# A change to a kernel

A Trainium2 kernel in raw Bass. Each change is traced through the code before it is run; then its result is given, and at the end why.

## The inputs

From the reference program:

~~~python
D_MODEL = 2048
BATCH = 1
SEQ = 256
DEPTH = 1
DEC_BATCH = 8
DEC_SEQ = 4
PAST_LEN = 2048
PAGE_SIZE = 128
D_MIX = D_MODEL
D_MLSTM = D_MIX // 2
N_HEADS = 4
HEAD_DIM = D_MLSTM // N_HEADS
D_CONV = D_MIX - D_MLSTM
CONV_WIDTH = 31
D_FF = 5632
CHUNK = 64
EPS = 1e-6
FFN_RES = 0.5
D_IN = 4 * D_MLSTM + 2 * D_CONV + 2 * N_HEADS
kernel_name = "hymba_mlstm_conformerconv_macaron_step"
_drawn_inputs = setup_inputs
def setup_inputs(seed: int = 0) -> dict:
    key = jax.random.key(seed)
    ks = iter(jax.random.split(key, 40))
    nrm = lambda shape, s: jax.random.normal(next(ks), shape, jnp.float32) * s
    gain = lambda shape: 1.0 + nrm(shape, 0.05)
    Lr = DEPTH
    b_f = jnp.broadcast_to(jnp.linspace(3.0, 6.0, N_HEADS, dtype=jnp.float32), (Lr, N_HEADS)) + nrm((Lr, N_HEADS), 0.01)
    return {
        "x_prompt": nrm((BATCH, SEQ, D_MODEL), 1.0),
        "x_sample": nrm((DEC_BATCH, DEC_SEQ, D_MODEL), 1.0),
        "state_mlstm_C": nrm((Lr, DEC_BATCH, N_HEADS, HEAD_DIM, HEAD_DIM), 0.1),
        "state_mlstm_n": nrm((Lr, DEC_BATCH, N_HEADS, HEAD_DIM), 0.1),
        "state_mlstm_m": nrm((Lr, DEC_BATCH, N_HEADS), 1.0),
        "state_conv": nrm((Lr, DEC_BATCH, CONV_WIDTH - 1, D_CONV), 0.5),
        "g_ffn1_pre": gain((Lr, D_MODEL)),
        "w_ffn1_gate": nrm((Lr, D_MODEL, D_FF), D_MODEL ** -0.5),
        "w_ffn1_up": nrm((Lr, D_MODEL, D_FF), D_MODEL ** -0.5),
        "w_ffn1_down": nrm((Lr, D_FF, D_MODEL), D_FF ** -0.5),
        "g_ffn1_post": gain((Lr, D_MODEL)),
        "g_mix_pre": gain((Lr, D_MODEL)),
        "w_in": nrm((Lr, D_MODEL, D_IN), D_MODEL ** -0.5),
        "b_igate": nrm((Lr, N_HEADS), 0.1),
        "b_fgate": b_f,
        "w_dw": nrm((Lr, CONV_WIDTH, D_CONV), CONV_WIDTH ** -0.5),
        "b_dw": nrm((Lr, D_CONV), 0.02),
        "g_conv_ln": gain((Lr, D_CONV)),
        "b_conv_ln": nrm((Lr, D_CONV), 0.02),
        "w_out": nrm((Lr, D_MIX, D_MODEL), D_MIX ** -0.5),
        "g_mix_post": gain((Lr, D_MODEL)),
        "g_ffn2_pre": gain((Lr, D_MODEL)),
        "w_ffn2_gate": nrm((Lr, D_MODEL, D_FF), D_MODEL ** -0.5),
        "w_ffn2_up": nrm((Lr, D_MODEL, D_FF), D_MODEL ** -0.5),
        "w_ffn2_down": nrm((Lr, D_FF, D_MODEL), D_FF ** -0.5),
        "g_ffn2_post": gain((Lr, D_MODEL)),
    }
def setup_inputs(seed=0):
    import zlib
    import numpy as np
    out = dict(_drawn_inputs(seed))
    spreads = {}
    factors = {'b_dw': 3.473, 'b_conv_ln': 7.614, 'g_ffn2_post': 3.455}
    for name, (base, spread) in spreads.items():
        noise = np.random.default_rng([zlib.crc32(name.encode()), seed]).standard_normal(out[name].shape)
        drawn = base * np.exp(spread * noise) if base else spread * noise
        out[name] = __import__('jax').numpy.asarray(drawn.astype(out[name].dtype))
    for name, factor in factors.items():
        out[name] = (out[name] * factor).astype(out[name].dtype)
    return out
~~~

## The kernel

This version passes the check below. Parts that the changes do not touch are left out, as marked.

~~~python
from contextlib import ExitStack
import concourse.bass as bass
import concourse.mybir as mybir
import numpy as np
F32 = mybir.dt.float32
F32R = mybir.dt.float32r
ALU = mybir.AluOpType
ACT = mybir.ActivationFunctionType
AX_X = mybir.AxisListType.X
P = 128
D_MODEL = 2048
D_FF = 5632
SEQ = 256
NB, NT = 8, 4
NS = NB * NT
TOK = SEQ + NS
H, DH = 4, 256
DC = DH // P
D_MLSTM = H * DH
D_CONV = D_MODEL - D_MLSTM
# ... lines 21 to 24 left out
CC = D_CONV // P
# ... lines 26 to 52 left out
V_BDW = V_TAP + CC * TAPS
V_GLN = V_BDW + CC
V_BLN = V_GLN + CC
VEC = V_BLN + CC
R_BM, R_EM, R_GK, R_WI, ROWS = 0, TOK, 2 * TOK, 3 * TOK, 3 * TOK + NS
HI_AT, LO_AT = 64, 96
PADT = 1 + SEQ + NB * (1 + NT)
UP_W = HIST + SEQ + NB * (HIST + NT)
DEC_AT = HIST + SEQ
DEC_W = HIST + NT
NEW_C = UP_W - SEQ
MIX = H * HEAD_TILES * XC // CH
CONV_AT = (0, 20, 44, 68)
KEYS_AT = (8, 32, 56, 80)
GATE_O_AT = (28, 52, 76, 92)
TAP_PAIRS = (4, 3, 3, 4)
# ... lines 69 to 75 stand in the diff
    for h in range(H):
        for n, kind in enumerate(("a0", "b0", "a1", "b1")):
            kinds[CONV_AT[h] // 2 + n] = (h, kind)
        for n, kind in enumerate(("k0", "k1", "v0", "v1", "q0", "q1")):
            kinds[KEYS_AT[h] // 2 + n] = (h, kind)
        for n, kind in enumerate(("o0", "o1")):
            kinds[GATE_O_AT[h] // 2 + n] = (h, kind)
    return kinds
TILE_KINDS = tile_kinds()
def tile_of(h, kind):
# ... lines 86 to 90 left out
def dve_splits(g, i=None):
    if HEAD_P + MIX_FROM + LOOK <= g < HEAD_P + MIX + 8:
        return g - HEAD_P - LOOK in DVE_LO
# ... lines 94 to 100 left out
class Chain:
    def __init__(self, eng, sem):
        self.eng, self.sem, self.base, self.k, self.i, self.per = eng, sem, 0, 0, None, 0
    def link(self, ins):
        ins.then_inc(self.sem, 1)
        self.k += 1
        self.eng.wait_ge(self.sem, at(self.base + self.k, self.per, self.i))
    def enter(self, i, per):
        self.base, self.k, self.i, self.per = self.base + self.k, 0, i, per
    def leave(self, times):
        assert self.k == self.per, (self.k, self.per)
        self.base, self.k, self.i, self.per = self.base + self.per * times, 0, None, 0
def hybrid_layer_kernel(nc, stream, x_in, vecs, gate_vec, c_in, n_in, conv_in,
                        y_out, cp_out, np_out, cs_out, ns_out, m_out, conv_out):
    with ExitStack() as ctx:
        def sb(name, shape, dt=F32):
            return ctx.enter_context(nc.sbuf_tensor(name, shape, dt))
        def sem(name):
            return ctx.enter_context(nc.semaphore(name))
# ... lines 120 to 125 left out
        ones = sb("ones", [P, P])
        ident = sb("ident", [P, P])
# ... lines 128 to 136 left out
        scr = sb("scr", [P, 7, TOK])
        arena = [-(-nc.sbuf_base // 32) * 32]
        pad_bytes = -(-4 * PADT // 32) * 32
        def place(name, shape, dt=F32, where=None):
            t = nc.alloc_sbuf_tensor_at(name, shape, dt, offset=where if where is not None else arena[0])
            if where is None:
                arena[0] += -(-4 * int(np.prod(shape[1:])) // 32) * 32
            return t
        xl = place("xl", [P, XC, TOK], F32R)
        mix_at = arena[0]
        hh = place("hh", [P, FF_HALVES[0], TOK], F32R)
        hl = place("hl", [P, FF_HALVES[0], TOK], F32R)
        y_at = arena[0]
        y = place("y", [P, XC, TOK])
        y_end = arena[0]
        assert arena[0] <= nc.sbuf_usable_end, arena
        arena[0] = mix_at
        mh = place("mh", [P, D_MLSTM // P, TOK], F32R)
        ml = place("ml", [P, D_MLSTM // P, TOK], F32R)
        qkvo = place("qkvo", [P, 4, DC, TOK])
        yc = place("yc", [P, CC, TOK])
        c_at = arena[0]
        C = place("C", [P, NB, DC, DH])
        lfb = place("lfb", [H, PADT], F32, c_at)
        lfm = place("lfm", [H, PADT], F32, c_at + pad_bytes)
        igp = place("igp", [H, PADT], F32, c_at + 2 * pad_bytes)
        one = place("one", [H, PADT], F32, c_at + 3 * pad_bytes)
        mrun = place("mrun", [H, PADT], F32, c_at + 4 * pad_bytes)
        cpr = place("cpr", [P, DC, DH])
        rows_at = arena[0]
        rows = place("rows", [H, ROWS])
        rows2 = place("rows2", [P, ROWS], F32R, rows_at)
        bc = place("bc", [P, ROWS])
        vtok = place("vtok", [P, 2, DH])
        ktg = place("ktg", [P, 2, DH])
        k4 = place("k4", [P, DH], F32R)
        v4 = place("v4", [P, DH], F32R)
        vs = place("vs", [P, DH])
        wt = place("wt", [P, SEQ + P + NS])
        st = place("st", [P, SEQ + P + NS])
        col = place("col", [P, 6, H])
        qw = place("qw", [P, DC, 2, NS])
        assert arena[0] <= y_end, (arena, y_end)
        arena[0] = y_end
        gt = place("gt", [H, 5, TOK], F32, arena[0])
        rows_hi = place("rows_hi", [H, ROWS], F32R, arena[0])
        vm = place("vm", [P, NB, DH], F32R)
        upad_at = arena[0]
        upad = place("upad", [P, 2, UP_W])
        prod_at = arena[0]
        prod = place("prod", [P, NT, NB, TAPS])
        lnb = place("lnb", [P, 7, TOK], F32, upad_at)
        assert upad_at + 4 * 7 * TOK <= arena[0]
        mask4 = place("mask4", [P, 4, NB], F32, prod_at)
        n0 = place("n0", [P, H, DC, NB])
        nns = place("nns", [P, H, DC, NB])
        nnp = place("nnp", [P, H, DC])
        nred = place("nred", [P, DC, NB])
        ntmp = place("ntmp", [P, DC, NB])
        mask = place("mask", [P, NB])
        qwn = place("qwn", [P, DC, NS])
        pick = place("pick", [P, H], F32R)
        gv = place("gv", [H, 2 + NB])
        mout = place("mout", [H, 1 + NB])
        assert arena[0] <= nc.sbuf_usable_end, (arena, nc.sbuf_usable_end)
        rowc = ssq[0:H, :]
# ... lines 203 to 206 left out
        psum = ctx.enter_context(nc.psum_tensor("bank", [P, 8, 512], F32))
        bank = [psum[:, i, :] for i in range(8)]
# ... lines 209 to 219 left out
        sq_ready, ssq_added, ssq_clear = sem("sq_ready"), sem("ssq_added"), sem("ssq_clear")
        xsq_ready, xsq_sum, t_ready = sem("xsq_ready"), sem("xsq_sum"), sem("t_ready")
        norm_sum, norm_sd = sem("norm_sum"), sem("norm_sd")
        norm_fac, norm_row, rstd_ready, rpost_ready = (sem("norm_fac"), sem("norm_row"), sem("rstd_ready"),
                                                       sem("rpost_ready"))
        y_scaled, y_new, y_pool, pool_t = sem("y_scaled"), sem("y_new"), sem("y_pool"), sem("pool_t")
        sig_ready, gated, h_f32, h_hi, h_ready = (sem("sig_ready"), sem("gated"), sem("h_f32"),
                                                  sem("h_hi"), sem("h_ready"))
        dve_chain, pool_chain = sem("dve_chain"), sem("pool_chain")
# ... lines 229 to 235 stand in the diff
        tap_chain, red_ready, prod_ready = sem("tap_chain"), sem("red_ready"), sem("prod_ready")
        conv_done, ysum_added = sem("conv_done"), sem("ysum_added")
        w_exp, w_ready, wz_ready, mask_ready = sem("w_exp"), sem("w_ready"), sem("wz_ready"), sem("mask_ready")
        tr_done, dec_hi, dec_lo, vm_ready, tr_evicted = (sem("tr_done"), sem("dec_hi"), sem("dec_lo"),
                                                         sem("vm_ready"), sem("tr_evicted"))
        kv4_ready = sem("kv4_ready")
        qw_ready, den_ready = sem("qw_ready"), sem("den_ready")
        qc_done, qc_evicted, cu_done, cu_evicted = (sem("qc_done"), sem("qc_evicted"), sem("cu_done"),
                                                    sem("cu_evicted"))
# ... lines 245 to 251 left out
        ln_sum, ln_cent, ln_sq, ln_pair, ln_sqsum = (sem("ln_sum"), sem("ln_cent"), sem("ln_sq"), sem("ln_pair"),
                                                     sem("ln_sqsum"))
# ... lines 254 to 271 left out
        def four(ap):
            return ap.unsqueeze(2).broadcast_to([P, DC, P // NS, NS])
        g_f, g_az, g_e, g_arg, g_wi = (gt[:, k, :] for k in range(5))
        def conv_a(h, j):
            return scr[:, j if h == 0 else 0, :]
        def conv_b(h, j):
            return scr[:, 5 + j if h == 0 else 1, :]
        def conv_sig(h, j):
            return scr[:, 2 + j if h == 0 else 2, :]
# ... lines 281 to 317 left out
        def _(pe):
# ... lines 319 to 375 left out
            def keep_warm(n, out=bank[3]):
                for _ in range(n):
                    pe.matmul(out[:, 0:P], ones[:, :], ones[:, :], start=True, stop=True)
            def feature_sums():
                pe.matmul(bank[4][:, 0:TOK], ones[:, :], y[:, 0, :], start=True, stop=True).then_inc(norm_sum, 1)
            def token_sums(src, first, last):
                for c, lo in enumerate(BLOCKS):
                    mm = pe.matmul(bank[4][:, c:c + 1], src[:, lo:lo + P], ones[:, 0:1],
                                   start=first and c == 0, stop=last, skip_group_check=True)
                if last:
                    mm.then_inc(norm_sum, 1)
            def post_norm(stage, banks):
# ... lines 388 to 393 left out
                for b in banks:
                    for c, (lo, n) in enumerate(((0, P), (P, P), (2 * P, NS))):
                        mm = pe.matmul(bank[b][:, lo:lo + n], nfac[:, c:c + 1].broadcast_to([P, P]),
                                       ident[:, P - n:P], start=True, stop=True)
                    mm.then_inc(norm_row, 1)
# ... lines 399 to 440 left out
            post_norm(0, (4,))
            keep_warm(6)
            project_first(GATE_T, GATE_P, XC)
            def broadcast_rows(h):
                if h == 0:
                    pe.wait_ge(args_ready, 1)
                    pe.wait_ge(rows_ready, 5)
                    pe.wait_ge(tile_evicted, tile_of(0, "k1") + 1)
                else:
# ... lines 450 to 461 stand in the diff
                        pe.matmul(bank[7][:, 4 * t:4 * t + 4], rowc[:, t * P:(t + 1) * P], I4, start=True, stop=True)
                        pe.matmul(bank[7][:, 8 + 4 * t:12 + 4 * t], rows[:, R_GK + t * P:R_GK + (t + 1) * P], I4,
                                  start=True, stop=True)
                    for j in range(P // NS):
                        pe.matmul(bank[7][NS * j:NS * (j + 1), 16:20], rowc[:, SEQ:TOK], I4,
                                  start=True, stop=True, tile_position=(0, NS * j))
                        mm = pe.matmul(bank[7][NS * j:NS * (j + 1), 20:24], rows[:, R_GK + SEQ:R_GK + TOK], I4,
                                       start=True, stop=True, tile_position=(0, NS * j))
                    mm.then_inc(colT_done, 1)
            def to_token_major(h):
# ... lines 472 to 475 left out
                for j, src in enumerate((2, 1)):
                    for c in range(DC):
                        mm = pe.transpose(bank[7][:, (2 * j + c) * P:(2 * j + c + 1) * P],
                                          kv4[:, src - 1, c, :], ident[:, :])
                mm.then_inc(tr_done, 1)
                pe.wait_ge(bc_ready, 2 * h + 2)
                for b, src in ((5, 2), (6, 1)):
                    for t in range(2):
                        for c in range(DC):
                            mm = pe.transpose(bank[b][:, (2 * t + c) * P:(2 * t + c + 1) * P],
                                              qkvo[:, src, c, t * P:(t + 1) * P], ident[:, :])
                    mm.then_inc(tr_done, 1)
            def scores(h):
# ... lines 489 to 491 left out
                for lo, n, s, m, l in ((0, SEQ, 0, P, 0), (SEQ, P, P, P, P), (SEQ + P, NS, SEQ, NS, SEQ)):
                    for c in range(DC):
                        mm = pe.matmul(bank[7][0:m, lo:lo + n], k[:, c, s:s + m], q[:, c, l:l + n], start=(c == 0),
                                       stop=(c == DC - 1))
                mm.then_inc(sc_done, 1)
            def query_memory(h):
# ... lines 498 to 500 left out
                if h == H - 1:
                    pe.wait_ge(ln_t, CC)
                for r in range(NB // Q_GROUP):
                    for c in range(DC):
                        for j in range(Q_GROUP):
                            mm = pe.matmul(bank[4][NS * j:NS * (j + 1), 0:DH], qw[:, c, r, :],
# ... lines 507 to 509 left out
                mm.then_inc(qc_done, 1)
            def denominators(h):
# ... lines 512 to 514 left out
                pe.matmul(out[:, 0:SEQ], ones[:, :], st[:, 0:SEQ], start=True, stop=False, skip_group_check=True)
                pe.matmul(out[:, P:TOK], ones[:, :], st[:, SEQ:SEQ + P + NS], start=False, stop=False,
                          skip_group_check=True)
                pe.matmul(out[:, SEQ:TOK], ones[:, :], qwn[:, 0, :], start=False, stop=True, skip_group_check=True)\
                    .then_inc(num_done, 1)
            def attend(h):
# ... lines 521 to 523 left out
                for e in range(DC):
                    out = bank[5 + e]
                    cols = slice(e * P, (e + 1) * P)
# ... lines 527 to 532 left out
                    own = bass.AP(ident, 0, [[P, P], [Q_GROUP * NT, NB // Q_GROUP], [NS + NT, Q_GROUP], [1, NT]])
                    pe.matmul(out[:, SEQ:TOK], qct[:, cols], own, start=False, stop=True, skip_group_check=True)\
                        .then_inc(num_done, 1)
            def update_memory(h, b):
# ... lines 537 to 543 left out
                for c in range(DC):
                    if b < NB:
                        mm = pe.matmul(out[:, c * DH:(c + 1) * DH], k4[:, c * P:(c + 1) * P], vm[:, b, :],
                                       start=True, stop=True)
                    else:
                        for t in range(2):
                            mm = pe.matmul(out[:, c * DH:(c + 1) * DH], ktg[:, t, c * P:(c + 1) * P],
                                           vtok[:, t, :], start=(t == 0), stop=(t == 1))
                mm.then_inc(cu_done, 1)
            def ln_mean():
# ... lines 554 to 563 stand in the diff
                for h in range(H):
                    k = p - KEYS_AT[h]
# ... lines 566 to 574 stand in the diff
                    if (k, j) == (14, 5):
                        denominators(h)
                    if (k, j) == ((17, 5) if late else (15, 5)):
                        attend(h)
                    b = updates.get((k - LATE[h], j))
                    if b is not None:
                        update_memory(h, b)
# ... lines 582 to 588 stand in the diff
            for p in range(MIX_FROM, MIX):
                T, g = HEAD_T + p // 2, HEAD_P + p
                if p % 2 == 0:
                    tile_start(T, 0, None)
                piece_start(g, 0, None)
                for j in range(CH):
                    k = p % 2 * CH + j
                    last = multiply(T, g, j, k, xh, xl, k == 0, k == XC - 1)
                    if j == CH - 1:
                        last.then_inc(piece_done, 1)
                    between(p, j)
            def multiply_conv(T, g, j, k, last):
# ... lines 601 to 604 left out
                pe.matmul(out, wh, xh[:, CC + k, :], start=False, stop=False)
# ... lines 606 to 619 left out
            for n in range(4 * CC):
# ... lines 621 to 657 left out
        def _(act):
            def split_hi(g, per=0, i=None):
# ... lines 660 to 664 left out
                act.activation(whi[:, g % SLOTS, :], raw[:, g % SLOTS, :], ACT.Copy).then_inc(hi_ready, 1)
            def load_table(k, func):
                act.activation(warm[:, k:k + 1], ones[:, 0:1], func)
            def pre_root(k):
                act.wait_ge(norm_sum, k + 1)
                act.activation(scr[:, 6, :], bank[4][:, 0:TOK], ACT.Sqrt, scale=1.0 / D_MODEL, bias=eps[:, 0:1])\
                   .then_inc(norm_sd, 1)
            def post_root(k, factor):
                act.wait_ge(norm_sum, k + 1)
                act.activation(nsd[:, 0:3], bank[4][:, 0:3], ACT.Sqrt, scale=factor / D_MODEL,
                               bias=eps[:, int(factor > 1):int(factor > 1) + 1]).then_inc(norm_sd, 1)
            def x_operands(g, pre, n_new, splits):
                for c in range(XC):
# ... lines 678 to 681 left out
                    act.activation(xh[:, c, :], x[:, c, :], ACT.Copy, scale=gain(pre, c)).then_inc(x_hi, 1)
                    act.activation(y[:, c, :], x[:, c, :], ACT.Square).then_inc(xsq_ready, 1)
            def first_operands():
# ... lines 685 to 690 left out
                def high(c):
                    group = [a <= c < b for a, b in X_GROUPS].index(True)
                    act.wait_ge(x_landed[group], 16)
                    act.activation(xh[:, c, :], x[:, c, :], ACT.Copy, scale=gain("g_ffn1_pre", c)).then_inc(x_hi, 1)
# ... lines 695 to 697 left out
                act.activation(whi[:, 0, 0:FIRST * P], raw[:, 0, 0:FIRST * P], ACT.Copy).then_inc(first_hi, 1)
# ... lines 699 to 702 left out
                act.activation(whi[:, 0, FIRST * P:PIECE], raw[:, 0, FIRST * P:PIECE], ACT.Copy).then_inc(hi_ready, 1)
# ... lines 704 to 713 left out
            def ffn(g, T, f_from, sq_from, norm_at):
                for half, n in enumerate(FF_HALVES):
                    def gate_up(i, T, f, k, before, after):
# ... lines 717 to 721 left out
                        act.activation(scr[:, 2, :], scr[:, f % 2, :], ACT.Sigmoid).then_inc(sig_ready, 1)
# ... lines 723 to 725 left out
                        act.activation(hh[:, k, :], scr[:, 4, :], ACT.Copy).then_inc(h_hi, 1)
# ... lines 727 to 752 left out
            def down_body(g, T, tiles, n, per, i, half, sq_from, d0, norm_at):
                t = 0
                for p in range(per):
                    split_hi(g + p + LOOK, per, i)
                    if (p + 1) * CH >= (t + 1) * n:
                        if half == 1:
# ... lines 759 to 769 left out
                            if norm_at == 5:
                                act.activation(y[:, c, :], src, ACT.Copy, scale=gain("g_ffn2_post", c))\
                                   .then_inc(y_scaled, 1)
                            elif c == XC - 1:
                                act.activation(y[:, c, :], src, ACT.Copy).then_inc(tile_evicted, 1)
# ... lines 775 to 783 left out
            def gate_logs():
# ... lines 785 to 787 left out
                act.activation(g_e, g_az, ACT.Exp, scale=-1.0).then_inc(e_ready, 1)
                act.wait_ge(e_ready, 1)
                act.activation(bank[4][0:H, 0:TOK], g_e, ACT.Ln, bias=ones[0:H, 0:1]).then_inc(ln_ready, 1)
            def gate_rows():
                act.wait_ge(args_ready, 1)
                for k in range(2):
                    act.activation(compact(rows[:, R_EM:R_EM + TOK], k), padded(mrun, k), ACT.Exp, scale=-1.0)\
                       .then_inc(rows_ready, 1)
                act.activation(rows[:, R_GK:R_GK + SEQ], rowc[:, 0:SEQ], ACT.Exp, bias=rows[:, SEQ - 1:SEQ])\
                   .then_inc(rows_ready, 1)
                act.activation(rows[:, R_GK + SEQ:R_GK + TOK], g_arg[:, 0:NS], ACT.Exp).then_inc(rows_ready, 1)
                act.activation(rows[:, R_WI:ROWS], g_wi[:, 0:NS], ACT.Exp).then_inc(rows_ready, 1)
                act.wait_ge(rows_ready, 5)
                act.activation(rows_hi[:, :], rows[:, :], ACT.Copy).then_inc(rows_split_hi, 1)
                act.activation(rows2[HI_AT:HI_AT + H, :], rows[:, :], ACT.Copy).then_inc(rows_split_hi, 1)
            def conv_part(h, c):
                if h == 0 and c == 9:
                    act.wait_ge(tile_evicted, tile_of(0, "b1") + 1)
                    act.activation(scr[:, 2:4, :], scr[:, 5:7, :], ACT.Sigmoid).then_inc(sigb_ready, 2)
                if h and c in (4, 8):
# ... lines 808 to 810 left out
                    act.activation(scr[:, 2, :], scr[:, 1, :], ACT.Sigmoid).then_inc(sigb_ready, 1)
# ... lines 812 to 818 left out
            def head_part(h, k):
# ... lines 820 to 822 left out
                if k == 7:
# ... lines 824 to 826 left out
                    half = ROWS // 2
                    for n in range(2):
                        act.wait_ge(rowsT_done, 2 * h + n + 1)
                        act.activation(bc[:, n * half:(n + 1) * half], bank[5 + n][:, 0:half], ACT.Copy)\
# ... lines 831 to 842 left out
                if k == 8:
# ... lines 844 to 846 left out
                    for n in range(2):
                        last = act.activation(kv4[:, n, :, :].rearrange("p c (j t) -> p c j t", j=P // NS),
                                              four(qkvo[:, 1 + n, :, SEQ:TOK]), ACT.Copy)
                    last.then_inc(kv4_ready, 1)
                if k == 10:
# ... lines 852 to 854 left out
                    act.activation(vs[:, :], bank[7][:, 0:DH], ACT.Copy)
                    act.activation(v4[:, :], bank[7][:, 0:DH], ACT.Copy, scale=col[:, 5, h:h + 1])
                    act.activation(k4[:, :], bank[7][:, DH:2 * DH], ACT.Copy).then_inc(dec_hi, 1)
                if k == 11:
                    act.wait_ge(tr_done, 3 * h + 3)
                    act.activation(vtok[:, :, :].rearrange("p t e -> p (t e)"), bank[5][:, :], ACT.Copy)
                    for t in range(2):
                        last = act.activation(ktg[:, t, :], bank[6][:, t * DH:(t + 1) * DH], ACT.Copy,
                                              scale=col[:, 2 + t, h:h + 1])
                    last.then_inc(tr_evicted, 1)
                if k in (12, 13):
                    act.wait_ge(dec_lo, h + 1)
                    act.wait_ge(mask_ready, 1)
                    for b in range(4 * (k - 12), 4 * (k - 11)):
                        act.activation(vm[:, b, :], v4[:, :].bitcast(F32), ACT.Copy, scale=mask[:, b:b + 1])\
                           .then_inc(vm_ready, 1)
                if k == 15:
# ... lines 872 to 874 left out
                    act.activation(scr[:, 4, :], bank[7][:, 0:TOK], ACT.Abs).then_inc(den_ready, 1)
                if k == (16 if LATE[h] else 15):
# ... lines 877 to 879 left out
                    act.activation(qct[:, :], bank[4][:, 0:DH], ACT.Copy).then_inc(qc_evicted, 1)
# ... lines 881 to 884 left out
            def gate_part(h, o):
                if o in (2, 4):
# ... lines 887 to 890 left out
                    act.activation(qkvo[:, 3, e, :], scr[:, 3, :], ACT.Sigmoid).then_inc(osig_ready, 1)
                if o in ((7, 7) if h == H - 1 else (5, 7)):
                    for e in (0, 1) if h == H - 1 else ((o - 5) // 2,):
                        act.wait_ge(hm_ready, 2 * h + e + 1)
                        act.activation(mh[:, h * DC + e, :], hm[:, e, :], ACT.Copy).then_inc(hm_hi, 1)
            def ln_part(p):
                if p == 90:
# ... lines 898 to 900 left out
                    act.activation(lnb[:, 0:4, :], yc[:, 0:4, :], ACT.Square).then_inc(ln_sq, 1)
                    act.wait_ge(ln_cent, 2)
                    act.activation(lnb[:, 4:7, :], yc[:, 4:7, :], ACT.Square).then_inc(ln_sq, 1)
                    act.activation(scr[:, 0, :], yc[:, 7, :], ACT.Square).then_inc(ln_sq, 1)
                if p == 93:
                    act.wait_ge(ln_var, 1)
                    act.activation(scr[:, 2, :], scr[:, 1, :], ACT.Sqrt).then_inc(ln_sd, 1)
                if p in (94, 95):
                    for c in range(4 * (p - 94), 4 * (p - 93)):
                        act.wait_ge(ln_t, c + 1)
                        out = lnb[:, c, :] if c < 7 else scr[:, 0, :]
                        act.activation(out, yc[:, c, :], ACT.Sigmoid, bias=vec[:, V_BLN + c:V_BLN + c + 1])\
                           .then_inc(ln_sig, 1)
                if p in (97, 98):
                    n = p - 97
                    act.wait_ge(piece_done, OUT_P)
                    act.wait_ge(ln_silu, 4 * (n + 1))
                    act.activation(xh[:, 4 * n:4 * n + 4, :], yc[:, 4 * n:4 * n + 4, :], ACT.Copy).then_inc(ln_hi, 1)
            for p in range(MIX_FROM, MIX + 8):
                split_hi(HEAD_P + p + LOOK)
                if p == MIX_FROM:
# ... lines 922 to 929 stand in the diff
                    gate_rows()
                    act.wait_ge(m_ready, 1)
                    act.dma_start(C[:, :, :, :], c_in[0]).then_inc(c_landed, 16)
                    act.dma_start(m_out[:, 0:NT], mout[:, 0:NT]).then_inc(m_stored, 16)
                    act.dma_start(m_out[:, NT:1 + NB], mout[:, NT:1 + NB]).then_inc(m_stored, 16)
                ln_part(p)
                for h in range(H):
                    conv_part(h, p - CONV_AT[h])
                    head_part(h, p - KEYS_AT[h])
                    gate_part(h, p - GATE_O_AT[h])
# ... lines 940 to 961 left out
            act.activation(y[:, XC - 1, :], last, ACT.Copy).then_inc(tile_evicted, 1)
# ... lines 963 to 970 left out
            act.activation(rpost[:, :], bank[5][:, 0:TOK], ACT.Copy).then_inc(rpost_ready, 1)
        @block.vector
        def _(dve):
            chain = Chain(dve, dve_chain)
            link = chain.link
# ... lines 976 to 981 left out
            def pre_factor(k):
                dve.wait_ge(norm_sd, k + 1)
                dve.reciprocal(rstd[:, :], scr[:, 6, :]).then_inc(rstd_ready, 1)
# ... lines 985 to 1011 left out
            def residual(g, stage, T, post, pre, n_x, n_new):
                dve.wait_ge(norm_row, stage + 1)
                for c in range(XC + 1):
                    if c < XC:
# ... lines 1016 to 1026 left out
                        dve.tensor_tensor(x[:, c, :], t, x[:, c, :], ALU.add).then_inc(x_new, 1)
# ... lines 1028 to 1032 left out
            def last_residual():
                dve.wait_ge(norm_row, 3)
                dve.wait_ge(y_scaled, LAST_GROUPS[-1][1])
                for n, (a, b) in enumerate(LAST_GROUPS):
# ... lines 1037 to 1039 left out
                    row = bank[4][:, 0:TOK].unsqueeze(1).broadcast_to([P, b - a, TOK])
                    link(dve.tensor_tensor(t, y[:, a:b, :], row, ALU.mult))
                    dve.tensor_tensor(x[:, a:b, :], t, x[:, a:b, :], ALU.add).then_inc(y_new, 1)
            def square_tree(k):
                dve.wait_ge(xsq_ready, k)
                n = XC // 2
                while n:
                    ins = dve.tensor_tensor(y[:, 0:n, :], y[:, 0:n, :], y[:, n:2 * n, :], ALU.add)
                    if n > 1:
                        link(ins)
# ... lines 1050 to 1052 left out
            def evict_scaled(T, tper, i, out, k=None):
                src = bank[tile_bank(T)][:, 0:TOK]
                if k is None:
                    ins = dve.tensor_tensor(out, src, rstd[:, :], ALU.mult)
                else:
                    ins = dve.scalar_tensor_tensor(out=out, in0=src, scalar=k, in1=rstd[:, :], op0=ALU.mult,
# ... lines 1059 to 1061 left out
            def ffn(g, T, f_from, norm_at):
                for half, n in enumerate(FF_HALVES):
                    def gate_up(i, T, f, k, done, before, between):
# ... lines 1065 to 1067 left out
                        evict_scaled(T, 4, i, scr[:, f % 2, :])
# ... lines 1069 to 1071 left out
                        evict_scaled(T + 1, 4, i, scr[:, 3, :])
                        dve.wait_ge(gated, at(f + 1, 2, i))
                        dve.tensor_tensor(scr[:, 4, :], scr[:, 5 + f % 2, :], scr[:, 3, :], ALU.mult).then_inc(h_f32, 1)
                        dve.wait_ge(h_hi, at(f + 1, 2, i))
                        dve.tensor_tensor(hl[:, k, :], scr[:, 4, :], hh[:, k, :].bitcast(F32), ALU.subtract)\
# ... lines 1077 to 1098 left out
            def down_body(g, T, tiles, n, per, i, half, d0):
                t = 0
                for p in range(per):
                    split_lo(g + p + LOOK, per, i)
                    if (p + 1) * CH >= (t + 1) * n:
# ... lines 1104 to 1113 left out
                        else:
                            ins = dve.tensor_tensor(out, src, out, ALU.add)
                        ins.then_inc(tile_evicted, 1)
            def evict(p):
# ... lines 1118 to 1122 left out
                if kind[0] == "a":
                    if h:
                        dve.wait_ge(u_ready, 2 * h + j)
                    ins = dve.tensor_tensor(conv_a(h, j), src, rstd[:, :], ALU.mult)
                elif kind[0] == "b":
                    if h:
                        dve.wait_ge(sigb_ready, 2 * h + j)
                    ins = dve.tensor_tensor(conv_b(h, j), src, rstd[:, :], ALU.mult)
                elif kind[0] == "k":
                    ins = dve.scalar_tensor_tensor(out=qkvo[:, 1, j, :], in0=src, scalar=DH ** -0.5, in1=rstd[:, :],
                                                   op0=ALU.mult, op1=ALU.mult)
                elif kind[0] == "v":
                    ins = dve.tensor_tensor(qkvo[:, 2, j, :], src, rstd[:, :], ALU.mult)
                elif kind[0] == "q":
                    ins = dve.tensor_tensor(qkvo[:, 0, j, :], src, rstd[:, :], ALU.mult)
                else:
                    if 2 * h + j:
                        dve.wait_ge(osig_ready, 2 * h + j)
                    ins = dve.tensor_tensor(scr[:, 3, :], src, rstd[:, :], ALU.mult)
                ins.then_inc(tile_evicted, 1)
            first_operands()
            square_tree(XC)
            ffn(0, 0, 0, 0)
            post_factor(1)
            residual(GATE_P, 0, GATE_T, "g_ffn1_post", "g_mix_pre", XC, 0)
            square_tree(2 * XC)
            m0 = gv[:, 2:2 + NB].rearrange("h (b t) -> h b t", t=1)
            dve.wait_ge(small_landed, 32)
            dve.wait_ge(pads_ready, 2)
# ... lines 1152 to 1159 stand in the diff
            gates, raw_f, raw_i = bank[tile_bank(GATE_T)], bank[4][0:H, 0:TOK], bank[tile_bank(GATE_T)][0:H, 0:TOK]
            log_f, b_run = bank[4][0:H, 0:TOK], bank[tile_bank(GATE_T)][0:H, 0:PADT]
            bm_dec = bank[4][0:H, 0:NS].rearrange("h (b t) -> h b t", b=NB)
            link(dve.tensor_tensor(raw_f, gates[32:32 + H, 0:TOK], rstd[32:32 + H, :], ALU.mult))
            dve.tensor_scalar(g_f, raw_f, gv[:, 1:2], None, ALU.add).then_inc(gf_ready, 1)
            dve.tensor_tensor(raw_i, raw_i, rstd[0:H, :], ALU.mult).then_inc(tile_evicted, 1)
            dve.wait_ge(tile_evicted, GATE_T + 1)
            for k in range(2):
                dve.tensor_scalar(padded(igp, k), compact(raw_i, k), gv[:, 0:1], None, ALU.add)
            for p in (2, 4, 6, 8):
                evict(p)
            dve.wait_ge(ln_ready, 1)
            for row in (lfm, lfb):
                for k in range(2):
                    last = dve.scalar_tensor_tensor(out=padded(row, k), in0=compact(g_f, k), scalar=0.0,
                                                    in1=compact(log_f, k), op0=ALU.min, op1=ALU.subtract)
# ... lines 1176 to 1181 stand in the diff
            link(dve.tensor_tensor(bm_dec, padded(b_run, 1), padded(mrun, 1), ALU.subtract))
            dve.tensor_tensor(g_arg[:, 0:NS].rearrange("h (b t) -> h b t", b=NB), compact(rowc, 1),
                              bm_dec[:, :, NT - 1:NT].broadcast_to([H, NB, NT]), ALU.add)
            dve.tensor_tensor(g_wi[:, 0:NS].rearrange("h (b t) -> h b t", b=NB), bm_dec,
                              m0.broadcast_to([H, NB, NT]), ALU.add).then_inc(args_ready, 1)
            dve.tensor_copy(mout[:, 0:1], mrun[:, SEQ:SEQ + 1])
            dve.tensor_copy(mout[:, 1:1 + NB].rearrange("h (b t) -> h b t", t=1),
                            padded(mrun, 1)[:, :, NT - 1:NT]).then_inc(m_ready, 1)
            def tap(h, j, k):
                n = 2 * TAPS * h + 2 * k + j
# ... lines 1192 to 1194 left out
                if k == 0:
                    b = vec[:, V_BDW + 2 * h + j:V_BDW + 2 * h + j + 1]
                    ins = dve.tensor_scalar(out, up_prompt(j, SEQ), w, b, ALU.mult, ALU.add)
                else:
                    dve.wait_ge(tap_chain, n - 1)
                    ins = dve.scalar_tensor_tensor(out=out, in0=up_prompt(j, SEQ, k), scalar=w, in1=acc,
                                                   op0=ALU.mult, op1=ALU.add)
                ins.then_inc(tap_chain, 1)
            def conv_decode(h):
                for j in range(2):
# ... lines 1205 to 1212 left out
                    dve.tensor_reduce(y_dec, prod[:, :, :, :], AX_X, ALU.add).then_inc(red_ready, 1)
                for j in range(2):
# ... lines 1215 to 1217 left out
                    dve.tensor_scalar(yc[:, n, SEQ:TOK], yc[:, n, SEQ:TOK], vec[:, V_BDW + n:V_BDW + n + 1], None, ALU.add)\
# ... lines 1219 to 1232 left out
            def head_part(h, k):
                late = LATE[h] > 0
                if k == 4 and h == 0:
                    dve.wait_ge(rows_split_hi, 1)
                    dve.wait_ge(wz_ready, 1)
                    dve.tensor_tensor(rows2[LO_AT:LO_AT + H, :], rows[:, :], rows_hi[:, :].bitcast(F32), ALU.subtract)\
                       .then_inc(rows_split_lo, 1)
# ... lines 1240 to 1244 left out
                if k == 11:
# ... lines 1246 to 1250 left out
                    half = slice(2 * NS, P)
                    dve.tensor_tensor(k4[half, :], bank[7][half, DH:2 * DH], k4[half, :].bitcast(F32), ALU.subtract)\
                       .then_inc(dec_lo, 1)
                if k == 12:
# ... lines 1255 to 1259 left out
                    w = bc[:, R_WI:ROWS].rearrange("p (r i) -> p r i", r=groups).unsqueeze(1)
                    link(dve.tensor_tensor(bass.AP(qw, 0, [[DC * groups * NS, P], [groups * NS, DC], [NS + n, groups], [1, n]]),
                                           qkvo[:, 0, :, SEQ:TOK].rearrange("p c (r i) -> p c r i", r=groups),
                                           w.broadcast_to([P, DC, groups, n]), ALU.mult))
                    for r in range(groups):
                        old = n0[:, h, :, Q_GROUP * r:Q_GROUP * (r + 1)].unsqueeze(3).broadcast_to([P, DC, Q_GROUP, NT])
# ... lines 1266 to 1268 left out
                    link(last)
                    dve.tensor_tensor(qwn[:, 0, :], qwn[:, 0, :], qwn[:, 1, :], ALU.add).then_inc(qw_ready, 1)
# ... lines 1271 to 1281 left out
                if k == 15:
                    dve.wait_ge(den_ready, h + 1)
                    link(dve.tensor_tensor(scr[:, 4, :], scr[:, 4, :], bc[:, R_EM:R_EM + TOK], ALU.max))
                    dve.reciprocal(scr[:, 4, :], scr[:, 4, :]).then_inc(rden_ready, 1)
                first = k - 16 - LATE[h]
                for b in ((0, 1, 2), (3, 4), (5, 6, 7), (8,))[first] if 0 <= first < 4 else ():
                    dve.wait_ge(cu_done, (NB + 1) * h + b + 1)
                    src = bank[4 if b % 2 else 7][:, :]
                    if b < NB:
                        Cb = C[:, b, :, :].rearrange("p c e -> p (c e)")
                        g_st = bc[:, R_WI + b * NT + NT - 1:R_WI + (b + 1) * NT]
                        dve.scalar_tensor_tensor(out=Cb, in0=Cb, scalar=g_st, in1=src, op0=ALU.mult,
                                                 op1=ALU.add).then_inc(cu_evicted, 1)
# ... lines 1295 to 1300 left out
            def new_normaliser(h):
                dve.wait_ge(kg_ready, h + 1)
                dve.tensor_reduce(nnp[:, h, :], scr[:, 5:7, 0:SEQ], AX_X, ALU.add)
                g_st = bc[:, R_WI:ROWS].rearrange("p (b t) -> p b t", b=NB)[:, :, NT - 1:NT]
                for c in range(DC):
                    dve.tensor_tensor(ntmp[:, c, :], n0[:, h, c, :], g_st.rearrange("p b t -> p (b t)"), ALU.mult)
                link(dve.tensor_reduce(nred[:, :, :].rearrange("p c b -> p (c b)"),
                                       scr[:, 5:7, SEQ:TOK].rearrange("p c (b t) -> p c b t", b=NB), AX_X, ALU.add))
                dve.tensor_tensor(nns[:, h, :, :], ntmp[:, :, :], nred[:, :, :], ALU.add).then_inc(nn_ready, 1)
# ... lines 1310 to 1320 left out
                        dve.tensor_tensor(ml[:, h * DC + e, :], hm[:, e, :], mh[:, h * DC + e, :].bitcast(F32),
                                          ALU.subtract).then_inc(mix_ready, 1)
            def ln_part(p):
                mean = bank[4][:, 0:TOK]
                if p == 89:
                    dve.wait_ge(ln_sum, 1)
                    for n in range(2):
                        dve.scalar_tensor_tensor(out=yc[:, 4 * n:4 * n + 4, :],
                                                 in0=mean.unsqueeze(1).broadcast_to([P, 4, TOK]), scalar=-1.0 / D_CONV,
                                                 in1=yc[:, 4 * n:4 * n + 4, :], op0=ALU.mult, op1=ALU.add)\
# ... lines 1331 to 1338 stand in the diff
                    dve.tensor_scalar(scr[:, 1, :], mean, 1.0 / D_CONV, EPS, ALU.mult, ALU.add).then_inc(ln_var, 1)
                if p == 94:
                    dve.wait_ge(ln_sd, 1)
                    link(dve.reciprocal(mean, scr[:, 2, :]))
                    for c in range(CC):
                        dve.scalar_tensor_tensor(out=yc[:, c, :], in0=yc[:, c, :],
                                                 scalar=vec[:, V_GLN + c:V_GLN + c + 1], in1=mean,
                                                 op0=ALU.mult, op1=ALU.mult).then_inc(ln_t, 1)
                if p in (95, 96):
                    for c in range(4 * (p - 95), 4 * (p - 94)):
                        dve.wait_ge(ln_sig, c + 1)
                        sig = lnb[:, c, :] if c < 7 else scr[:, 0, :]
                        dve.scalar_tensor_tensor(out=yc[:, c, :], in0=yc[:, c, :],
                                                 scalar=vec[:, V_BLN + c:V_BLN + c + 1], in1=sig,
                                                 op0=ALU.add, op1=ALU.mult).then_inc(ln_silu, 1)
                if p in (97, 98):
                    n = p - 97
                    dve.wait_ge(ln_hi, n + 1)
                    dve.tensor_tensor(xh[:, CC + 4 * n:CC + 4 * n + 4, :], yc[:, 4 * n:4 * n + 4, :],
                                      xh[:, 4 * n:4 * n + 4, :].bitcast(F32), ALU.subtract).then_inc(conv_ready, 1)
            for p in range(MIX_FROM, MIX + 8):
# ... lines 1360 to 1363 left out
                for h in range(H):
                    head_part(h, p - KEYS_AT[h])
# ... lines 1366 to 1396 left out
        def _(pool):
# ... lines 1398 to 1408 left out
            def add_sq(stage, t, per=0, i=None):
                pool.wait_ge(sq_ready, at(XC * stage + t + 1, per, i))
                pool.tensor_tensor(ssq[:, :], ssq[:, :], sq[:, t % 2, :], ALU.add).then_inc(ssq_added, 1)
                pool.wait_ge(ssq_added, at(SQ_BUFS + (XC - 1) * stage + t + 1, per, i))
            def ffn(g, T, f_from, stage, k):
                for half, n in enumerate(FF_HALVES):
                    def gate_up(i, f, before, after):
# ... lines 1416 to 1418 left out
                        pool.tensor_tensor(scr[:, 5 + f % 2, :], scr[:, f % 2, :], scr[:, 2, :], ALU.mult)\
# ... lines 1420 to 1452 left out
            pool.memset(ident[:, :], 0.0).then_inc(pool_chain, 1)
            pool.memset(ones[:, :], 1.0).then_inc(ssq_added, SQ_BUFS)
# ... lines 1455 to 1457 left out
            pool.affine_select(out=ident[:, :], in_=ident[:, :], compare_op=ALU.not_equal, fill=1.0, base=0,
# ... lines 1459 to 1481 left out
            def conv_part(h, c):
# ... lines 1483 to 1493 left out
                if c == TAPS_FROM[h] + -(-TAPS // TAP_PAIRS[h]) + 1:
                    for j in range(2):
                        pool.wait_ge(conv_done, 2 * h + j + 1)
                        pool.tensor_tensor(ysum[:, :], ysum[:, :], yc[:, 2 * h + j, :], ALU.add).then_inc(ysum_added, 1)
                        pool.wait_ge(ysum_added, 2 * h + j + 1)
            def head_part(h, k):
                if k == 8:
# ... lines 1501 to 1504 left out
                    for c in range(DC):
                        last = pool.tensor_tensor(scr[:, 5 + c, :], qkvo[:, 1, c, :], bc[:, R_GK:R_GK + TOK], ALU.mult)
# ... lines 1507 to 1518 left out
            def gate_part(h, o):
                if o in (3, 5):
# ... lines 1521 to 1523 left out
                    pool.tensor_tensor(qkvo[:, 3, e, :], qkvo[:, 3, e, :], scr[:, 4, :], ALU.mult).then_inc(ro_ready, 1)
            for p in range(MIX_FROM, MIX + 8):
# ... lines 1526 to 1533 left out
                for h in range(H):
                    conv_part(h, p - CONV_AT[h])
                    head_part(h, p - KEYS_AT[h])
# ... lines 1537 to 1555 left out
            for n, (a, b) in enumerate(LAST_POOL):
                row = rpost[:, :].unsqueeze(1).broadcast_to([P, b - a, TOK])
                pool.tensor_tensor(y[:, a:b, :], y[:, a:b, :], row, ALU.mult).then_inc(pool_t, 1)
                pool.wait_ge(pool_t, n + 1)
                pool.tensor_tensor(x[:, a:b, :], y[:, a:b, :], x[:, a:b, :], ALU.add).then_inc(y_pool, 1)
# ... lines 1561 to 1579 left out
def kernel(**inputs):
# ... lines 1581 to 1602 left out
    assert len(stream) == PIECES
    col = lambda v: v.reshape(-1, P).T
    vecs = np.concatenate(
        [col(a[g][0]) for g in GAINS]
        + [a["w_dw"][0].T.reshape(CC, P, TAPS).transpose(1, 0, 2).reshape(P, CC * TAPS)]
# ... lines 1608 to 1637 left out
~~~

## The check

Each version is built for the chip and then run in the instruction-level simulator with its race detector on. The run must end, and the outputs must be finite and agree with the reference within bounds. A version can fail by a data race, a semaphore race, a deadlock, NaN or inf, wrong values, a read of memory that it has not written, or a refusal by the build. The simulator fills memory that was never written with NaN and refuses most reads of bytes that still belong to an earlier tile. The race detector takes semaphore waits and drains, with what follows from them, as order. Queue order serves between TensorE's matmuls and transposes, except in the row-tile case below; on another engine it does not order a compute instruction's write after an earlier compute instruction's read, whatever the distance. It also counts as data races, when nothing orders them, two engines on one PSUM bank and 32-partition quadrant, reads included; two matmuls from different row tiles of one tiling mode into one bank and quadrant; and two Pool instructions in which different Q7 cores both read or both write the same 16 partitions, the cores being counted from each operand's start partition. A wait on an engine's compute instruction covers its earlier compute instructions. Most reads of SBUF or PSUM bytes last written under another tensor's name are refused, padding included.

## Change 1, to the kernel above

~~~diff
--- before.py
+++ after.py
@@ -69,7 +69,7 @@
 TAPS_FROM = (13, 10, 10, 10)
 LATE = (3, 0, 0, 3)
 MIX_FROM = (FIRST - 1) * XC // CH
-DVE_LO = {h + k for h in KEYS_AT[1:3] for k in (12, 13, 14, 20, 21)} | {h + k for h in KEYS_AT[:1] for k in (18, 20, 23)} | {87, 99}
+DVE_LO = {h + k for h in KEYS_AT[1:3] for k in (12, 13, 14, 20, 21)} | {h + k for h in KEYS_AT[:1] for k in (18, 20, 23)} | {87, 92, 95, 96, 97, 98, 100}
 Q_GROUP = 4
 def tile_kinds():
     kinds = [None] * (H * HEAD_TILES)
@@ -229,7 +229,7 @@
         pads_ready, gf_ready, az_ready, e_ready, ln_ready = (sem("pads_ready"), sem("gf_ready"), sem("az_ready"),
                                                              sem("e_ready"), sem("ln_ready"))
         args_ready, rows_ready, m_ready = sem("args_ready"), sem("rows_ready"), sem("m_ready")
-        rows_split_hi, rows_split_lo = sem("rows_split_hi"), sem("rows_split_lo")
+        rows_zero, rows_split_hi, rows_split_lo = sem("rows_zero"), sem("rows_split_hi"), sem("rows_split_lo")
         rowsT_done, colT_done, bc_ready, col_ready = (sem("rowsT_done"), sem("colT_done"), sem("bc_ready"),
                                                       sem("col_ready"))
         hist_landed, sigb_ready, u_ready = sem("hist_landed"), sem("sigb_ready"), sem("u_ready")
@@ -450,12 +450,11 @@
                     pe.wait_ge(hm_ready, 2 * h)
                     pe.wait_ge(cu_evicted, (NB + 1) * h)
                 half = ROWS // 2
-                own = pick[HI_AT:LO_AT + H, h:h + 1].broadcast_to([LO_AT + H - HI_AT, P])
-                both = rows2[HI_AT:LO_AT + H, :]
+                own = pick[:, h:h + 1].broadcast_to([P, P])
                 pe.wait_ge(rows_split_hi, 2)
                 pe.wait_ge(rows_split_lo, 1)
-                pe.matmul(bank[5][:, 0:half], own, both[:, 0:half], start=True, stop=True).then_inc(rowsT_done, 1)
-                pe.matmul(bank[6][:, 0:half], own, both[:, half:ROWS], start=True, stop=True).then_inc(rowsT_done, 1)
+                pe.matmul(bank[5][:, 0:half], own, rows2[:, 0:half], start=True, stop=True).then_inc(rowsT_done, 1)
+                pe.matmul(bank[6][:, 0:half], own, rows2[:, half:ROWS], start=True, stop=True).then_inc(rowsT_done, 1)
                 if h == 0:
                     I4 = ident[0:H, 0:H]
                     for t in range(2):
@@ -554,10 +553,8 @@
                 pe.wait_ge(ysum_added, 2 * H)
                 pe.matmul(bank[4][:, 0:TOK], ones[:, :], ysum[:, :], start=True, stop=True).then_inc(ln_sum, 1)
             def ln_squares():
-                pe.wait_ge(ln_pair, 2)
-                for c in range(CC // 2):
-                    mm = pe.matmul(bank[4][:, 0:TOK], ones[:, :], lnb[:, c, :], start=(c == 0), stop=(c == CC // 2 - 1))
-                mm.then_inc(ln_sqsum, 1)
+                pe.wait_ge(ln_pair, 1)
+                pe.matmul(bank[4][:, 0:TOK], ones[:, :], lnb[:, 0, :], start=True, stop=True).then_inc(ln_sqsum, 1)
             updates = {(16, 1): 0, (16, 4): 1, (16, 7): 2, (17, 2): 3, (17, 5): 4, (18, 0): 5, (18, 3): 6, (18, 6): 7,
                        (19, 1): 8}
             def between(p, j):
@@ -566,9 +563,9 @@
                     late = LATE[h] > 0
                     if (k, j) == (6, 2):
                         broadcast_rows(h)
-                    if (k, j) == (9, 2):
+                    if (k, j) == (9, 5):
                         to_token_major(h)
-                    if (k, j) == (13, 1):
+                    if (k, j) == (13, 1 if h else 3):
                         scores(h)
                     if (k, j) == ((16, 1) if late else (14, 1)):
                         query_memory(h)
@@ -582,7 +579,7 @@
                 if (p, j) == (MIX_FROM, CH - 1):
                     pe.wait_ge(xsq_sum, 2)
                     feature_sums()
-                if (p, j) == (89, 0):
+                if (p, j) == (89, 3):
                     ln_mean()
                 if (p, j) == (92, 2):
                     ln_squares()
@@ -922,8 +919,8 @@
                     load_table(2, ACT.Sqrt)
                     pre_root(2)
                     load_table(7, ACT.Exp)
-                    wide = ones[HI_AT:LO_AT + H, 0:1].broadcast_to([LO_AT + H - HI_AT, ROWS])
-                    act.activation(rows2[HI_AT:LO_AT + H, :], wide, ACT.Copy, scale=0.0)
+                    act.activation(rows2[:, :], ones[:, 0:1].broadcast_to([P, ROWS]), ACT.Copy, scale=0.0)\
+                       .then_inc(rows_zero, 1)
                 if p == 9:
                     gate_logs()
                 if p == 12:
@@ -1152,8 +1149,7 @@
             dve.tensor_copy(resets(igp), m0)
             dve.tensor_reduce(mask[:, :], mask4[:, :, :].rearrange("p j b -> p b j"), AX_X, ALU.add)\
                .then_inc(mask_ready, 1)
-            own = slice(HI_AT, LO_AT + H)
-            dve.tensor_tensor(pick[own, :], ident[own, HI_AT:HI_AT + H], ident[own, LO_AT:LO_AT + H], ALU.add)
+            dve.tensor_tensor(pick[:, :], ident[:, HI_AT:HI_AT + H], ident[:, LO_AT:LO_AT + H], ALU.add)
             pre_factor(2)
             dve.wait_ge(rstd_ready, 2)
             dve.wait_ge(piece_done, HEAD_P + MIX_FROM)
@@ -1176,6 +1172,7 @@
             link(last)
             dve.tensor_tensor_scan(b_run, one[:, :], lfb[:, :], 0.0, ALU.mult, ALU.add)
             link(dve.tensor_tensor_scan(mrun[:, :], lfm[:, :], igp[:, :], 0.0, ALU.add, ALU.max))
+            dve.wait_ge(rows_zero, 1)
             for k in range(2):
                 dve.tensor_tensor(compact(rows[:, R_BM:R_BM + TOK], k), padded(b_run, k), padded(mrun, k), ALU.subtract)
                 last = dve.tensor_tensor(compact(rowc, k), padded(igp, k), padded(b_run, k), ALU.subtract)
@@ -1331,8 +1328,10 @@
                            .then_inc(ln_cent, 1)
                 if p == 91:
                     dve.wait_ge(ln_sq, 3)
-                    dve.tensor_tensor(lnb[:, 0:3, :], lnb[:, 0:3, :], lnb[:, 4:7, :], ALU.add).then_inc(ln_pair, 1)
-                    dve.tensor_tensor(lnb[:, 3, :], lnb[:, 3, :], scr[:, 0, :], ALU.add).then_inc(ln_pair, 1)
+                    dve.tensor_tensor(lnb[:, 0:3, :], lnb[:, 0:3, :], lnb[:, 4:7, :], ALU.add)
+                    link(dve.tensor_tensor(lnb[:, 3, :], lnb[:, 3, :], scr[:, 0, :], ALU.add))
+                    link(dve.tensor_tensor(lnb[:, 0:2, :], lnb[:, 0:2, :], lnb[:, 2:4, :], ALU.add))
+                    dve.tensor_tensor(lnb[:, 0, :], lnb[:, 0, :], lnb[:, 1, :], ALU.add).then_inc(ln_pair, 1)
                 if p == 93:
                     dve.wait_ge(ln_sqsum, 1)
                     dve.wait_ge(sigb_ready, 2 * H)
~~~

### Trace

1. The hunks, in order.
- `DVE_LO`: `{87, 99}` becomes `{87, 92, 95, 96, 97, 98, 100}`; read by `dve_splits`.
- New semaphore `rows_zero`.
- `broadcast_rows`: `own` and `rows2` go from partitions 64..99 to all 128; banks 5 and 6.
- `ln_squares`: one matmul on `lnb[:, 0, :]` into bank 4, wait `ln_pair` 1 instead of 2.
- `between`: `to_token_major` (9,2) to (9,5); `scores` for h=0 (13,1) to (13,3).
- `ln_mean` (89,0) to (89,3).
- ScalarE zero fill of `rows2` over 128 partitions, increments `rows_zero`.
- `pick` written on 128 partitions.
- VectorE waits on `rows_zero` before writing `rows`.
- `ln_part` at p == 91: four adds folding into `lnb[:, 0, :]`, one `ln_pair` increment.

2. Layout. TOK = 256 + 32 = 288, ROWS = 3·288 + 32 = 896, half = 448. `rows = place("rows", [H, ROWS])` and `rows2 = place("rows2", [P, ROWS], F32R, rows_at)` start at the same offset, each 3584 bytes per partition. `rows` is partitions 0..3 of those bytes. So `rows2[0:4, :]` and `rows[:, :]` are the same memory under two names. In the old code `rows2` was touched only on 64..99, which is disjoint from 0..3.

3. Writers of partitions 0..3 in the new code, in order.
- ScalarE at p == MIX_FROM: `act.activation(rows2[:, :], ..., scale=0.0).then_inc(rows_zero, 1)`. All 128 partitions, name `rows2`, value 0.
- VectorE: `dve.wait_ge(rows_zero, 1)`, then `compact(rows[:, R_BM:R_BM + TOK], k)` for k = 0, 1. Columns 0..287, name `rows`.
- ScalarE `gate_rows`: `rows[:, R_EM:...]` columns 288..575, `rows[:, R_GK:...]` 576..863, `rows[:, R_WI:ROWS]` 864..895, name `rows`.
Is zero fill against the VectorE write a race? The wait on `rows_zero` orders them. The ScalarE writes follow `act.wait_ge(args_ready, 1)`, and `args_ready` is raised by a VectorE instruction after that wait, so they are ordered after the fill too. After `gate_rows`, all 896 columns on partitions 0..3 were last written as `rows`.

4. Can `rows_zero` deadlock? ScalarE reaches the fill after `pre_root(2)`, which waits `norm_sum` 3 from `feature_sums` at (MIX_FROM, CH-1); that needs `xsq_sum` 2 from `square_tree(2 * XC)`, earlier on VectorE than the new wait. VectorE already passes `dve.wait_ge(ln_ready, 1)` from `gate_logs` at p == 9 before it, and the fill precedes that in ScalarE's program. One increment, one wait for 1, met without a cycle.

5. The new matmul read. `pe.matmul(bank[5][:, 0:half], own, rows2[:, 0:half], ...)` at p = KEYS_AT[0] + 6 = 14, j = 2, h = 0. It waits `args_ready` 1, `rows_ready` 5, `rows_split_hi` 2, `rows_split_lo` 1. These waits order it after every `rows` write of step 3. Partitions read, under the name `rows2`:
- 4..63, 68..95, 100..127: last written by the zero fill as `rows2`.
- 64..67: `act.activation(rows2[HI_AT:HI_AT + H, :], rows[:, :], ACT.Copy)`, as `rows2`.
- 96..99: the VectorE subtract into `rows2[LO_AT:LO_AT + H, :]`, as `rows2`.
- 0..3: columns 0..447 last written as `rows`.
Does any line rewrite 0..3 as `rows2` after `gate_rows`? The fill runs once and is forced before the `rows` writes by the new wait. The printed `rows2` writes hit only 64..67 and 96..99, and `rows` is still read in the same `broadcast_rows` call (`rows[:, R_GK + t * P:...]` into bank 7), so its bytes must still be held as `rows`. The check states that most reads of bytes last written under another tensor's name are refused. The matmul reads 4 × 448 such elements on every schedule.

6. Would the values be right, leaving the name aside? `pick[p, h] = ident[p, 64+h] + ident[p, 96+h]` is 1 at p = 64+h and 96+h, 0 elsewhere. Partitions 0..3 contribute 0 × finite values, provided the exp rows are finite. So the sum is hi + lo as before. The fault is the refused read, not the arithmetic. A second question: `rows2` is float32r, while 0..3 hold plain fp32 results; the Trainium skill does not say whether the build objects to that, so no build refusal is counted.

7. Operand legality. `own` is [128,128] broadcast from `pick[:, h:h+1]`, moving operand [128, 448], output 448 fp32 within one 512-column bank. K = 128 uses the full array, so no row tile is involved. The `pick` add has both SBUF inputs starting at partition 0, same quadrant. `pick` is declared [P, H] and is now written whole; TensorE reaches it through `args_ready`, raised later on VectorE.

8. The zero fill on wider partitions. `rows_at` lies in the arena reused from `mix_at`, over `hh`, `hl` or `y`. On 64..99 the old fill had the same timing; the new one adds the other partitions of the same columns. The fill sits after `pre_root(2)`, which follows the FFN's matmuls and `feature_sums` reading `y[:, 0, :]` after `square_tree`. Those readers work on all 128 partitions, so the wait on `norm_sum` that covers 64..99 covers the rest.

9. The layer-norm tree at p == 91. After `dve.wait_ge(ln_sq, 3)`: add 1 writes `lnb` 0..2 = sq0+sq4, sq1+sq5, sq2+sq6. Add 2 writes `lnb` 3 = sq3 + sq7 (`scr[:, 0, :]`) and is linked; the wait on it covers add 1. Add 3 writes 0..1 from 0..1 and 2..3, linked. Add 4 gives `lnb[:, 0, :]` = all eight squares and raises `ln_pair` to 1, which `ln_squares` awaits. The later ScalarE sigmoid into `lnb[:, c, :]` waits `ln_t`, which follows `ln_sqsum`. The two extra `link` calls raise `chain.k` outside an `enter`/`leave` pair as far as printed; the counts stay consistent because each `link` adds one increment, raises `k` by one and waits for `base + k`. This part is ordered and sums correctly.

10. Moves in `between`. `to_token_major` and `scores` shift by 3 and 2 slots inside the same piece; `ln_mean` likewise within p = 89, still behind `ysum_added` 8 and before `piece_done` of that piece when CH exceeds 5, which the existing keys (16, 7) imply. Their inner waits are partly left out; relative order among the TensorE helpers is unchanged.

11. `DVE_LO`. The uses of `dve_splits` on VectorE and Pool are in lines left out; the new pieces 92..100 come far after p = 14 in any case.

12. Weighing. Step 5 gives a certain fault on every schedule at p = 14: the bank 5 matmul reads partitions 0..3 of `rows2`, last written as `rows`. It is fully ordered by semaphores, so it is no race; it is a refused read. Anything from the `DVE_LO` change or the tree would come at p ≥ 87, later. The forecast is a refusal of that read as memory holding another tensor's data.

Verdict before the run: it reads memory that it has not written, or goes out of bounds (chance of passing: 12 in 100).

### Result

The version read memory that it had not written, or went out of bounds.

~~~text
RuntimeError: Attempt to read data for sbuf tensor rows2_65 (id: 40) accessed memory that's potentially conflicting with
  - rows_64 (line 141, 
~~~

## Trying a fix

Step 5 found it: tensor `rows2_65` reading bytes that conflict with `rows_64` is the 128-partition `rows2` matmul meeting partitions 0..3; the message is cut after "line 141,". A repair must separate the two tensors. `vtok` and `ktg`, 4096 adjacent bytes, hold the 3584 of `rows` until their first writes.

~~~diff
--- before.py
+++ after.py
@@ -164,8 +164,8 @@
         mrun = place("mrun", [H, PADT], F32, c_at + 4 * pad_bytes)
         cpr = place("cpr", [P, DC, DH])
+        rows2 = place("rows2", [P, ROWS], F32R)
+        bc = place("bc", [P, ROWS])
         rows_at = arena[0]
-        rows = place("rows", [H, ROWS])
-        rows2 = place("rows2", [P, ROWS], F32R, rows_at)
-        bc = place("bc", [P, ROWS])
+        rows = place("rows", [H, ROWS], F32, rows_at)
         vtok = place("vtok", [P, 2, DH])
         ktg = place("ktg", [P, 2, DH])
~~~

Partitions 0..3 of `rows2` keep their zeros, so the matmul reads 128 partitions under one name. The space total is unchanged. ScalarE overwrites `rows` at k == 11 only after `tr_done`, which follows the TensorE reads and its waits on both row splits. The new risk is a left-out later reader of `rows`, or an earlier user of `vtok` or `ktg`; neither seems likely. A fault in the untested later hunks remains possible. Chance of passing: 85 in 100.

The patched version passed the check.

The pass confirms that parting `rows2` from `rows` removes the refused read; the patched version was not run on a chip. The patch cures the overlap and keeps the 128-partition matmul. Its cost is that the bytes of `rows` are now borrowed from `vtok` and `ktg`, and no assert guards that fit. By the printed lines the zero fill and the writes of `rows` no longer share bytes, so `dve.wait_ge(rows_zero, 1)` is not needed between them; it still orders the fill before the subtract into `rows2[LO_AT:LO_AT + H, :]`, which `dve.wait_ge(rows_split_hi, 1)` orders too. Later readers of `rows` in left-out lines were a guess. That a repair must separate the two tensors is too strict: operands kept on partitions 64..99 would also avoid the read, but that would undo the widening.

## Why change 1 failed

The deciding rule is the check's: most reads of bytes last written under another tensor's name are refused, and this matmul's read is one of them. In the kernel before the change the matmuls read only `rows2[HI_AT:LO_AT + H, :]`, partitions 64..99, clear of the partitions 0..3 of `rows`.

By the code `pick` is 0 on partitions 0..3 and the accesses are ordered, so a chip would add 0 times those values: likely only the checker objects, provided they are finite (not run).

The trace in hindsight. Step 5 decided it, on the layout of step 2 and the writer order of step 3. The result settles the float32r doubt of step 6: the build accepted the kernel. Step 4 rested on left-out lines for the `xsq_sum` increment, and steps 10 and 11 on left-out lines; the patched version keeps the wait of step 4 and the changes of steps 9 to 11 and passes, so they hold in the simulator. The finiteness assumed in step 6 was not tested by itself. The patched version needs it too, although partitions 0..3 of `rows2` keep their zeros: partitions 64..67 hold copies of `rows`, and for each head three of the four meet a 0 in `pick`. Its outputs are finite, which speaks for the assumption.

To carry over. When a change widens a read of a tensor that may share memory with others, list every tensor that overlaps the newly read bytes, at the same offset or not, and find under which name each of those bytes was last written; a zero weight on them does not save the read.
